# A change to a kernel

A Trainium2 kernel in raw Bass. Each change is traced through the code before it is run; then its result is given, and at the end why.

## The inputs

From the reference program:

~~~python
D_MODEL = 1024
BATCH = 1
SEQ = 256
DEPTH = 2
HEAD_DIM = 64
GLA_WIDTH = D_MODEL // 4
GLA_HEADS = GLA_WIDTH // HEAD_DIM
GLA_GATE_RANK = 16
GLA_GATE_TAU = 16.0
GLA_CHUNK = 16
SSD_WIDTH = D_MODEL // 2
SSD_HEADS = SSD_WIDTH // HEAD_DIM
SSD_GROUPS = 2
SSD_HEADS_PER_GROUP = SSD_HEADS // SSD_GROUPS
SSD_STATE = 64
SSD_CONV = 4
SSD_CHUNK = 64
SSD_XBC = SSD_WIDTH + 2 * SSD_GROUPS * SSD_STATE
RWKV_WIDTH = D_MODEL // 4
RWKV_HEADS = RWKV_WIDTH // HEAD_DIM
RWKV_DECAY_RANK = 64
RWKV_A_RANK = 64
RWKV_GATE_RANK = 128
RWKV_GN_EPS = 64e-5
MIX_WIDTH = GLA_WIDTH + SSD_WIDTH + RWKV_WIDTH
GLA_SPLITS = (GLA_WIDTH, GLA_WIDTH, GLA_WIDTH, GLA_WIDTH, GLA_GATE_RANK)
SSD_SPLITS = (SSD_WIDTH, SSD_XBC, SSD_HEADS)
RWKV_SPLITS = (RWKV_WIDTH, RWKV_WIDTH, RWKV_WIDTH, RWKV_DECAY_RANK, RWKV_A_RANK, RWKV_GATE_RANK)
GLA_COLS = sum(GLA_SPLITS)
SSD_COLS = sum(SSD_SPLITS)
RWKV_COLS = sum(RWKV_SPLITS)
N_IN = GLA_COLS + SSD_COLS + RWKV_COLS
N_EXPERTS = 16
TOP_K = 2
~~~

The reference program's inputs, by name, type and shape:

~~~text
x: float32 [1, 256, 1024]
w_in: float32 [2, 1024, 3352]
gla_w_alpha: float32 [2, 16, 256]
gla_b_alpha: float32 [2, 256]
gla_norm_g: float32 [2, 64]
ssd_conv_w: float32 [2, 4, 768]
ssd_conv_b: float32 [2, 768]
ssd_dt_bias: float32 [2, 8]
ssd_A_log: float32 [2, 8]
ssd_D: float32 [2, 8]
ssd_norm_g: float32 [2, 512]
rwkv_mu: float32 [2, 1024]
rwkv_w0: float32 [2, 256]
rwkv_w2: float32 [2, 64, 256]
rwkv_a0: float32 [2, 256]
rwkv_a2: float32 [2, 64, 256]
rwkv_g2: float32 [2, 128, 256]
rwkv_k_k: float32 [2, 256]
rwkv_k_a: float32 [2, 256]
rwkv_r_k: float32 [2, 4, 64]
rwkv_ln_g: float32 [2, 256]
rwkv_ln_b: float32 [2, 256]
w_out: float32 [2, 1024, 1024]
ln1_g: float32 [2, 1024]
ln1_b: float32 [2, 1024]
router_w: float32 [1024, 16]
router_b: float32 [16]
exp_w_gate: float32 [2, 16, 1024, 512]
exp_w_up: float32 [2, 16, 1024, 512]
exp_w_down: float32 [2, 16, 512, 1024]
ln2_g: float32 [2, 1024]
ln2_b: float32 [2, 1024]
~~~

## The kernel

This version passes the check below. Parts that the changes do not touch are left out, as marked.

~~~python
from contextlib import ExitStack
import concourse.bass as bass
import numpy as np
from concourse import mybir
ALU = mybir.AluOpType
ACT = mybir.ActivationFunctionType
AX = mybir.AxisListType
F32 = mybir.dt.float32
P = 128
HALF = 64
def hybrid_trunk(nc: bass.Bass, t: dict, out: bass.AP):
    L, D, N_IN = t["w_in"].shape
    S = t["x"].shape[1]
    TT = S // P
    KD = D // P
    NE = t["exp_w_gate"].shape[1]
    FF = t["exp_w_gate"].shape[3]
    FB = FF // P
    GW = t["gla_w_alpha"].shape[2]
    RANK = t["gla_w_alpha"].shape[1]
    SW = t["ssd_norm_g"].shape[1]
    SH = t["ssd_D"].shape[1]
    RW = t["rwkv_w0"].shape[1]
    HD = t["gla_norm_g"].shape[1]
    NH = GW // HD
# ... lines 26 to 30 left out
    CH = 64
    NC = S // CH
# ... lines 33 to 43 left out
    SL = 64
# ... lines 45 to 62 left out
    def expert_loads(l):
        def gate_up(e):
            for h in range(2):
                for kind in ("gate", "up"):
                    src = t[f"exp_w_{kind}"][l, e].rearrange("(p k) f -> p k f", k=KD)
                    yield f"{kind}{e}", h, [(halved(src, h), 0)]
        def down(e):
            src = t["exp_w_down"][l, e].rearrange("(p b) n -> p b n", b=FB)
# ... lines 71 to 84 left out
    slot_of, before, landed = [], [], []
    seen, holds, at = [0] * (NSLOT + MORE), [None] * (NSLOT + MORE), 0
# ... lines 87 to 93 left out
        at = (at + 1) % len(cycle)
# ... lines 95 to 100 left out
    for name, per in (("ssd_conv_w", TAPS * XB), ("ssd_conv_b", XB), ("rwkv_mu", 8), ("rwkv_w0", 2), ("rwkv_a0", 2),
                      ("rwkv_k_k", 2), ("rwkv_k_a", 2), ("rwkv_r_k", 2), ("gla_b_alpha", 2), ("ssd_norm_g", 4),
                      ("gla_norm_g", 1)):
        rows[name] = (n_rows, per)
        n_rows += L * per
    with ExitStack() as ctx:
        def sb(name, shape, dt=F32):
            return ctx.enter_context(nc.sbuf_tensor(name, shape, dt))
# ... lines 109 to 113 left out
        class Chain:
            def __init__(self, name):
                self.sem, self.n = ctx.enter_context(nc.semaphore(name)), 0
            def add(self, ins):
                ins.then_inc(self.sem, 1)
                self.n += 1
            def join(self, eng):
                eng.wait_ge(self.sem, self.n)
        bank = [ctx.enter_context(nc.psum_tensor(f"bank{i}", [P, 512], F32)) for i in range(8)]
# ... lines 123 to 125 left out
        ident = sb("ident", [P, P])
        ident2 = sb("ident2", [P, HD])
# ... lines 128 to 136 stand in the diff
        om_mu = sb("om_mu", [P, L * 8])
        om_ka = sb("om_ka", [P, L * 2])
        neg_w0 = sb("neg_w0", [P, L * 2])
        neg_a0 = sb("neg_a0", [P, L * 2])
        lr_w = sb("lr_w", [P, L, RW])
        g2_w = sb("g2_w", [P, L, RW])
# ... lines 143 to 167 left out
        def mx(name, shape):
            return mixers.enter_context(nc.sbuf_tensor(name, shape, F32))
        heads = mx("heads", [P, TT, D])
        gn_vec = mx("gn_vec", [P, 2, RW])
        gla_q = mx("gla_q", [P, 2, S])
        gla_k = mx("gla_k", [P, 2, S])
        gla_kt = mx("gla_kt", [P, TT, GW])
        gla_vg = mx("gla_vg", [P, TT, 2 * GW])
        z_tm = mx("z_rows", [P, TT, SW])
        xbc = mx("xbc", [P, XB, S])
        alr = mx("alr", [RANK, S])
        dt = mx("dt", [P, TT, SH])
        da = mx("da", [P, TT, SH])
        dte = mx("dte", [P, 4, SH])
# ... lines 182 to 188 stand in the diff
        b_cm = mx("b_cm", [P, 2, S])
        k_cm = mx("k_cm", [P, 2, S])
# ... lines 191 to 199 stand in the diff
        st_gla = mx("st_gla", [P, 2, NC, HD])
        st_ssd = mx("st_ssd", [P, 4 * HD])
        bonus = mx("bonus", [P, TT, NH])
        b_tm = mx("b_tm", [P, P])
        gn = mx("gn", [P, 2, TT, NH])
        rms = mx("rms", [P, TT, NH])
# ... lines 206 to 234 left out
        STEPS = dict(t_gather=1, t_gcol=1 / GU, t_turn=1, t_scat=1,
                     v_pick=1 / GU, v_gcol=1 / GU, v_gu=1, v_he=1, v_pick_t=1, v_ylo=1,
# ... lines 237 to 248 stand in the diff
                s_x=4, s_x1=8, s_route=1, s_mu=4, s_conv=3, s_low=2, s_sq=1, s_ez=1, s_ea=1, s_g=1, s_norm=1,
                s_e=3, s_turned=5,
                s_mv=2, s_lp=10, s_xa=2, s_qk=2, s_vg=2, s_z=2, s_gln=1, s_ge=1, s_silx=3, s_dtl=1, s_seg=4,
                s_edge=1, s_xs=3, s_rssd=2, s_gnr=1, s_rgla=1, s_cat=8, s_rstd=4, s_xhi=2, s_expl=1, s_pos=1, s_prow=2).items():
            SIG[name] = Signal(name, per)
        for name, per in STEPS.items():
            SIG[name] = Signal(name, int(per * ROUNDS * NE))
        def done(name, l, n=None):
            assert n is None or 1 <= n <= SIG[name].per
            return SIG[name](l, n)
        def slot_ap(slot):
            return ring[:, slot] if slot < NSLOT else ring_more[:, slot - NSLOT]
        def inc(ins, name, by=1):
            SIG[name].given += by
            return ins.then_inc(SIG[name].sem, by)
        def last_use(l, name, h):
# ... lines 265 to 268 left out
            return {"out": "t_mix", "gate": "t_wgu", "up": "t_wgu", "down": "t_wd"}.get(kind, "t_proj"), l, n
        def vcol(name, l, b):
            at, per = rows[name]
            return vec[:, at + l * per + b:at + l * per + b + 1]
        def halves(h):
# ... lines 274 to 285 stand in the diff
            eng.wait_ge(*done("v_flag", l))
            flag = eng.value_load(crowded[0:1, 0:1], min_val=0, max_val=1)
# ... lines 288 to 310 left out
        def experts_t(pe, l, rounds):
# ... lines 312 to 371 left out
            def scatter(n):
# ... lines 373 to 375 left out
                for j in range(TT):
                    for y in (y_hi, y_lo):
                        for hf in range(2):
                            ps = slice(SL * hf, SL * hf + SL)
# ... lines 380 to 435 left out
        def experts_s(act, l, rounds):
# ... lines 437 to 446 left out
            def y_high(n):
                act.wait_ge(*st.after_last("t_wd", "t_y_more", n))
# ... lines 449 to 473 left out
        def experts_v(dve, l, rounds):
# ... lines 475 to 490 left out
            def take_hidden(n):
                dve.wait_ge(*st.after_last("t_wgu", "t_hid_more", n))
# ... lines 493 to 497 left out
            def product(n):
                dve.wait_ge(*at("s_silu", n + 1))
                if n:
                    dve.wait_ge(*st.after_last("t_wd", "t_y_more", n - 1))
# ... lines 502 to 539 left out
            turned_pick(N - 2)
# ... lines 541 to 559 stand in the diff
        def _(sp):
            for j in range(TT):
                sp.dma_start(x_tm[:, j, :], t["x"][0, tile_(j), :]).then_inc(x_loaded, 16)
            def load_rows():
                sp.wait_ge(rows_zero, 1)
                for name, (at, per) in rows.items():
                    src = t[name]
                    if name == "gla_norm_g":
                        for h in range(2):
                            sp.dma_start(vec_rows[at:at + L, h * HD:(h + 1) * HD], src).then_inc(rows_loaded, 16)
# ... lines 570 to 577 left out
            for n, (l, name, h, parts) in enumerate(loads):
# ... lines 579 to 585 left out
                for src, c in parts:
                    dst = slot_ap(slot)
                    if c is None:
                        dst = dst.rearrange("p (b x) n -> p b (x n)", b=2)
                    else:
                        dst = dst[:, :, c:c + src.shape[2]]
                    sp.dma_start(dst, src).then_inc(slot_full[slot], 16)
            sp.wait_ge(*done("v_x2", L - 1))
            for j in range(TT):
                sp.dma_start(out[0, tile_(j), :], x_tm[:, j, :]).then_inc(stored, 16)
            sp.wait_ge(stored, 16 * TT)
        @block.gpsimd
        def _(pool):
# ... lines 599 to 604 left out
            def keep(ap, base, pattern, mult, op=ALU.is_ge):
                step(G.affine_select(out=ap, in_=ap, compare_op=op, fill=0.0, base=base, pattern=pattern,
                                     channel_multiplier=mult))
# ... lines 608 to 624 left out
            step(G.tensor_copy(ident_r[:], ident[:]))
            keep(tri_incl[:], 0, [[1, P]], -1)
            keep(tri_after[:], -1, [[-1, P]], 1)
            keep(tri_before[:], -1, [[1, P]], -1)
            step(G.iota(slot_row[:], [[1, S]], base=0, channel_multiplier=0, allow_small_or_imprecise_dtypes=True))
            for h in range(2):
# ... lines 631 to 650 stand in the diff
            G.memset(unit_gain[:], 1.0).then_inc(masks_done, 1)
# ... lines 652 to 664 left out
        def _(pe):
# ... lines 666 to 671 left out
            def rows_done(m):
                rows_chain.add(m)
                rows_chain.join(pe)
# ... lines 675 to 684 left out
                    turn_tile(j, "t_x")
            def project(l, i):
# ... lines 687 to 692 left out
                dst = bank[i % 2 if i < 13 else 5]
# ... lines 694 to 714 left out
            for l in range(L):
# ... lines 716 to 722 left out
                for i in range(4):
                    proj(i)
                    if l == 0 and i == 0:
                        pe.wait_ge(rows_loaded, 16 * (len(rows) + 1))
                        T.transpose(bank[4][:, 0:P], vec_rows[:], ident[:]).then_inc(vec_turned, 1)
# ... lines 728 to 767 left out
                for src, dst, ready in ((ar_cm[:, :, 0, :], bank[7], "v_ratio"), (k_cm, bank[3], "v_kcm"),
                                        (b_cm, bank[2], "v_bcm")):
                    pe.wait_ge(*done(ready, l))
                    for j in range(TT):
                        for b in range(2):
                            m = T.transpose(dst[:, j * RW + b * P:j * RW + b * P + P], src[:, b, tile_(j)], ident[:])
# ... lines 774 to 806 stand in the diff
                    for j in range(TT):
                        n = lev * TT + j
                        pe.wait_ge(*done("v_lvl", l, n + 1))
                        if lev == 0:
# ... lines 811 to 818 stand in the diff
                    for j in range(TT):
# ... lines 820 to 847 stand in the diff
                    for h in range(NH):
                        ps, b = halves(h)
                        m = T.matmul(bank[6][ps, (b * 2 + c - 1) * HD:(b * 2 + c) * HD], a_w1[pc, j, h, 0, :],
                                     tmq[pc, j, 0, h * HD:h * HD + HD], start=True, stop=True)
                    if c == 1:
                        rows_done(m)
# ... lines 854 to 889 stand in the diff
                def from_state(q, st, name):
                    for par in range(2):
                        for c in range(1, NC):
                            pc, j = halves(c)
                            for h in (par, par + 2):
                                ps, b = halves(h)
# ... lines 896 to 912 left out
                for g in range(2):
                    ps = slice(HALF * g, HALF * g + HALF)
                    for j in range(TT):
                        m = T.matmul(bank[3][:, (j * 2 + g) * P:(j * 2 + g) * P + P], xbc[ps, 4, tile_(j)],
                                     xbc[ps, 5, tile_(j)], start=True, stop=True)
                    if g == 0:
                        rows_done(m)
                inc(m, "t_cb")
                for q in range(4):
                    pe.wait_ge(*done("v_lhs", l, q + 1))
# ... lines 923 to 931 stand in the diff
                    pe.wait_ge(*done("s_xs", l, j + 1))
# ... lines 933 to 940 left out
                for g in range(2):
                    ps = slice(HALF * g, HALF * g + HALF)
# ... lines 943 to 947 left out
                for g in range(2):
                    ps = slice(HALF * g, HALF * g + HALF)
                    m = T.matmul(bank[6][:, 4 * HD * g:4 * HD * g + 4 * HD], xbc[ps, 5, tile_(1)], st_ssd[ps, :],
                                 start=True, stop=True)
                    if g == 0:
                        rows_done(m)
                inc(m, "t_yssd")
                pe.wait_ge(*done("v_gqk", l))
                pe.wait_ge(*done("v_w", l))
                for j in range(TT):
                    for b in range(2):
# ... lines 959 to 992 stand in the diff
                    for b in (2 * i, 2 * i + 1):
                        for j in range(TT):
                            m = T.transpose(bank[i][:, (b % 2) * S + P * j:(b % 2) * S + P * j + P],
                                            heads[:, j, b * P:b * P + P], ident[:])
                    inc(m, "t_cat")
# ... lines 998 to 1021 left out
                    turn_tile(j, "t_x1")
# ... lines 1023 to 1045 left out
        def _(dve):
            c = Chain("v_chain")
            def do(ins):
                c.add(ins)
                c.join(dve)
# ... lines 1051 to 1084 left out
            def layer_norm(l, which):
                def moments(j):
                    for hf in range(2):
                        if which == 0:
                            dve.wait_ge(*done("t_mix", l, 2 * j + hf + 1))
                        else:
                            dve.wait_ge(*done("t_scat", l))
                        cs = slice(hf * 512, hf * 512 + 512)
# ... lines 1093 to 1115 left out
            for l in range(L):
# ... lines 1117 to 1147 left out
                dve.wait_ge(*done("t_lowrank", l, 4))
# ... lines 1149 to 1152 left out
                dve.wait_ge(*done("t_lowrank", l, 3))
# ... lines 1154 to 1184 left out
                dve.wait_ge(*done("t_proj", l, 8))
# ... lines 1186 to 1192 left out
                inc(V.tensor_tensor(k_cm[:], rwc[:, 2:4], b_cm[:], ALU.mult), "v_kcm")
                dve.wait_ge(*done("v_kcm", l))
                inc(V.tensor_tensor(b_cm[:], fac[1], b_cm[:], ALU.mult), "v_bcm")
                dve.wait_ge(*done("s_e", l, 3))
                inc(V.tensor_tensor(ar_cm[:, :, 1, :], rwc[:, 0:2], fac[3], ALU.mult), "v_rcm")
                dve.wait_ge(*done("t_glaz", l))
# ... lines 1199 to 1219 stand in the diff
                                              op0=ALU.min, op1=ALU.subtract))
                    for b in range(2):
                        c.add(V.tensor_tensor_scan(sc[3][:, b], scan_reset[:], sc[1][:, b], 0.0, ALU.mult, ALU.add))
                    c.join(dve)
                    anchors(sc[3][:], anchor_g)
                    inc(minus_anchor(sc[3], sc[3], anchor_g), "v_gcum")
# ... lines 1226 to 1233 left out
                def ssd_dt():
# ... lines 1235 to 1238 left out
                    inc(V.tensor_tensor(da[:], dt[:], each(ssd_small[:, 1, l, :], TT), ALU.mult), "v_da")
                def seg_operands():
                    for q in range(4):
# ... lines 1242 to 1254 stand in the diff
                    for j in range(TT):
                        n = lev * TT + j
# ... lines 1257 to 1265 stand in the diff
                            inc(V.tensor_tensor(lvl[:, j], gmat[:, j, :, 0, 0, :],
                                                each(level_mask[:, lev + 2, :], NH), ALU.mult), "v_lvl")
                    if fill:
                        fill.pop(0)()
# ... lines 1270 to 1279 stand in the diff
                dve.wait_ge(*done("t_carry", l))
                inc(V.tensor_tensor(tm_t[:].rearrange("p b c n -> p (b c) n"),
                                    bank[6][:, 0:S].rearrange("p (b n) -> p b n", n=HD), each(ident2[:], 4), ALU.add), "v_carry")
                dve.wait_ge(*done("s_e", l, 3))
# ... lines 1284 to 1290 stand in the diff
                mean = gn[:, 0].rearrange("p j h -> p (j h)")
                dev = gn[:, 1].rearrange("p j h -> p (j h)")
                yc = big[:, 0:TT * RW].rearrange("p (h n) -> p h n", n=HD)
                sq = big[:, TT * RW:2 * TT * RW].rearrange("p (h n) -> p h n", n=HD)
# ... lines 1295 to 1337 left out
                dve.wait_ge(*done("t_sssd", l))
                inc(V.tensor_copy(st_ssd[:], bank[2][:, 0:4 * HD]), "v_sssd")
                for j in range(TT):
# ... lines 1341 to 1345 left out
                    if j:
                        dve.wait_ge(*done("t_yssd", l, 3))
                        tmp = cat(sc[2][:])
                        do(V.tensor_tensor(tmp.rearrange("p (h n) -> p h n", n=HD),
                                           bank[6][:].rearrange("p (h n) -> p h n", n=HD), wide(dte[:, 3, :], HD), ALU.mult))
# ... lines 1351 to 1363 stand in the diff
                        src = dst
                    inc(V.tensor_tensor(dst, src, wide(anchor_g[:, :, 2, i], HD), ALU.mult), "v_sgla")
# ... lines 1366 to 1375 left out
                dve.wait_ge(*done("t_ygla", l))
# ... lines 1377 to 1390 left out
                dve.wait_ge(*done("t_route", l))
# ... lines 1392 to 1433 left out
                dve.wait_ge(*done("t_slots", l))
# ... lines 1435 to 1442 left out
        def _(act):
            c = Chain("s_chain")
            def do(ins):
                c.add(ins)
                c.join(act)
# ... lines 1448 to 1458 left out
            for dst, src in small:
                act.dma_start(dst, src).then_inc(small_loaded, 16)
# ... lines 1461 to 1463 left out
            for l in range(L):
                for i in range(4):
                    act.wait_ge(*done("t_x", l, i + 1))
# ... lines 1467 to 1470 left out
                for i in range(4):
                    act.wait_ge(*done("t_proj", l, i + 1))
# ... lines 1473 to 1477 left out
                def conv(i):
                    act.wait_ge(*done("t_proj", l, i + 1))
# ... lines 1480 to 1491 left out
                act.wait_ge(*done("t_lowrank", l, 1))
# ... lines 1493 to 1496 left out
                act.wait_ge(*done("t_lowrank", l, 2))
# ... lines 1498 to 1501 left out
                act.wait_ge(*done("t_lowrank", l, 3))
# ... lines 1503 to 1519 left out
                act.wait_ge(*done("v_gz", l))
# ... lines 1521 to 1523 left out
                for n, (src, dst) in enumerate(((6, tmq[:, :, 2, :]), (4, None), (7, None), (3, tmq[:, :, 1, :]),
                                                (2, tmq[:, :, 0, :]))):
                    act.wait_ge(*done("t_turned", l, n + 1))
                    if n == 1:
                        ins = A.activation(bonus[:].rearrange("p j h -> p (j h)"), bank[4][:, 0:TT * NH], ACT.Copy)
                    elif n == 2:
                        for j in range(TT):
                            ins = A.activation(a_w1[:, j, :, 0, :], bank[7][:, j * RW:j * RW + RW]
                                               .rearrange("p (h n) -> p h n", n=HD), ACT.Copy)
                    else:
                        ins = A.activation(dst, bank[src][:].rearrange("p (j c) -> p j c", j=TT), ACT.Copy)
                    inc(ins, "s_turned")
                for i, (name, dst) in enumerate((("s_qk", gla_q), ("s_qk", gla_k))):
                    act.wait_ge(*done("t_proj", l, 9 + i))
# ... lines 1538 to 1549 stand in the diff
                    inc(A.activation(gla_vg[:, i, GW:], bank[i % 2][:, GW:], ACT.Silu), "s_vg")
                def zz(i):
                    act.wait_ge(*done("t_proj", l, 13 + i))
                    inc(A.activation(z_tm[:, i], bank[5 * i][:], ACT.Silu), "s_z")
                lp(0)
                act.wait_ge(*done("v_gcum", l))
# ... lines 1556 to 1566 left out
                for j in range(TT):
                    act.wait_ge(*done("t_xa", l, j + 1))
# ... lines 1569 to 1584 left out
                for q in range(4):
                    act.wait_ge(*done("t_seg", l, q + 1))
# ... lines 1587 to 1589 left out
                act.wait_ge(*done("t_gkt", l))
                inc(A.activation(gla_kt[:], bank[3][:].rearrange("p (j c) -> p j c", j=TT), ACT.Copy), "s_gln")
                def cat_cm(n, i):
                    act.wait_ge(*done("t_cat", l, n))
# ... lines 1594 to 1615 left out
                def x1_cm(j, i):
                    act.wait_ge(*done("t_x1", l, 4 * j + i + 1))
# ... lines 1618 to 1655 left out
~~~

## The check

Each version is built for the chip and then run in the instruction-level simulator with its race detector on. The run must end, and the outputs must be finite and agree with the reference within bounds. A version can fail by a data race, a semaphore race, a deadlock, NaN or inf, wrong values, a read of memory that it has not written, or a refusal by the build. The simulator fills memory that was never written with NaN and refuses most reads of bytes that still belong to an earlier tile. The race detector takes semaphore waits and drains, with what follows from them, as order. Queue order serves between TensorE's matmuls and transposes, except in the row-tile case below; on another engine it does not order a compute instruction's write after an earlier compute instruction's read, whatever the distance. It also counts as data races, when nothing orders them, two engines on one PSUM bank and 32-partition quadrant, reads included; two matmuls from different row tiles of one tiling mode into one bank and quadrant; and two Pool instructions in which different Q7 cores both read or both write the same 16 partitions, the cores being counted from each operand's start partition. A wait on an engine's compute instruction covers its earlier compute instructions. Most reads of SBUF or PSUM bytes last written under another tensor's name are refused, padding included.

## Change 1, to the kernel above

~~~diff
--- before.py
+++ after.py
@@ -128,9 +128,9 @@
         head_ones = sb("head_ones", [P, P])
         tri_incl = sb("tri_incl", [P, P])
         tri_after = sb("tri_after", [P, P])
-        chunk_mask = sb("chunk_mask", [P, 2, P])
-        level_mask = sb("level_mask", [P, 6, P])
-        level0_tm = sb("level0_tm", [P, P])
+        chunk_mask = sb("chunk_mask", [P, 2, CH])
+        level_mask = sb("level_mask", [P, 6, CH])
+        level0_tm = sb("level0_tm", [P, CH])
         scan_reset = sb("scan_reset", [P, S])
         vec_rows = sb("vec_rows", [P, P])
         vec = sb("vec", [P, n_rows])
@@ -182,7 +182,7 @@
         big = mx("big", [P, 16 * S])
         rwc = big[:, 0:8 * S].rearrange("p (b s) -> p b s", b=8)
         fac = [big[:, (8 + 2 * i) * S:(10 + 2 * i) * S].rearrange("p (b s) -> p b s", b=2) for i in range(4)]
-        gmat = big[:].rearrange("p (t h x y s) -> p t h x y s", t=TT, h=NH, x=2, y=2)
+        gmat = big[:, 8 * S:16 * S].rearrange("p (t h x y s) -> p t h x y s", t=TT, h=NH, x=2, y=2)
         sc = [mx(f"sc{i}", [P, 2, S]) for i in range(4)]
         tmq = mx("tmq", [P, TT, 3, RW])
         a_w1 = mx("a_w1", [P, TT, NH, 2, HD])
@@ -191,9 +191,12 @@
         ar_cm = mx("ar_cm", [P, 2, 2, S])
         anchor = mx("anchor", [P, 2, 3, NC])
         anchor_g = mx("anchor_g", [P, 2, 3, NC])
-        inv = mx("inv", [P, TT, NH, P])
-        inv_t = mx("inv_t", [P, TT, NH, P])
-        lvl = mx("lvl", [P, TT, NH, P])
+        inv = mx("inv", [P, TT, NH, CH])
+        inv_t = mx("inv_t", [P, TT, NH, CH])
+        lvl = mx("lvl", [P, TT, NH, CH])
+        seg_a = mx("seg_a", [P, 2, 4, P])
+        seg_b = mx("seg_b", [P, 2, 4, P])
+        xdt_tm = mx("xdt_rows", [P, TT, SW])
         tm_t = mx("tm_t", [P, 2, 2, HD])
         g_tm = mx("g_rows", [P, TT, RW])
         st_rw = mx("st_rw", [P, 2, NC, HD])
@@ -237,12 +240,12 @@
                      s_xg=1, s_silu=1, s_yhi=1)
         BOTH = ("t_wgu", "t_wd", "t_pos", "t_prow", "s_pos", "s_prow", "v_prow")
         for name, per in dict(
-                t_x=4, t_x1=8, t_proj=14, t_lowrank=4, t_turned=5, t_pair=8, t_ltm=2, t_mv=2, t_lp=10, t_inv=10, t_xa=2,
+                t_x=4, t_x1=8, t_proj=14, t_lowrank=4, t_turned=5, t_pair=2, t_ltm=1, t_mv=2, t_lp=10, t_inv=10, t_xa=2,
                 t_q=1, t_carry=1, t_srw=3, t_yrw=1, t_glaz=1, t_ssd_tm=3, t_edge=1, t_cb=1, t_seg=4, t_yssd=3,
-                t_sssd=1, t_gkt=1, t_gsc=2, t_sgla=1, t_ygla=1, t_cat=4, t_mix=4, t_route=1, t_slots=1, t_wgu=2 * NE, t_wd=2 * NE,
+                t_sssd=1, t_gkt=1, t_gsc=1, t_sgla=1, t_ygla=1, t_cat=4, t_mix=4, t_route=1, t_slots=1, t_wgu=2 * NE, t_wd=2 * NE,
                 t_pos=1, t_prow=2, t_hid_more=NE * (ROUNDS - 1), t_y_more=NE * (ROUNDS - 1),
                 v_proj=8, v_gates=2, v_ssmax=1, v_decay=1, v_ratio=1, v_bonus=1, v_kcm=1, v_bcm=1, v_rcm=1,
-                v_pair=8, v_inv0=2, v_lvl=10, v_inv=10, v_q=1, v_carry=1, v_srw=3, v_gz=1, v_gcum=1, v_gqk=1,
+                v_pair=4, v_inv0=2, v_lvl=10, v_inv=10, v_q=1, v_carry=1, v_srw=3, v_gz=1, v_gcum=1, v_gqk=1,
                 v_dt=1, v_da=1, v_lhs=4, v_w=4, v_xdt=2, v_xw=1, v_sssd=1, v_yssd=2,
                 v_gsc=2, v_sgla=3, v_gnvar=1, v_glasum=1, v_heads=3, v_var=4, v_x1=2, v_logit=1,
                 v_sel=1, v_flag=1, v_xlo=2, v_prow=2, v_x2=2,
@@ -274,12 +277,23 @@
             return slice(HALF * (h % 2), HALF * (h % 2) + HALF), h // 2
         def tile_(j):
             return slice(P * j, P * j + P)
+        def half(c):
+            return slice(HALF * c, HALF * c + HALF)
+        def chunk(j, c):
+            return slice(P * j + CH * c, P * j + CH * c + CH)
+        def col(i):
+            return slice(CH * i, CH * i + CH)
+        def by_row(h):
+            return 2 * (h % 2) + h // 2
         def each(ap, n):
             return ap.unsqueeze(1).to_broadcast([P, n, ap.shape[-1]])
         def wide(ap, n):
             return ap.unsqueeze(2).to_broadcast([P, ap.shape[1], n])
         V, A, T, G = nc.vector, nc.scalar, nc.tensor, nc.gpsimd
         block = ctx.enter_context(nc.Block())
+        pair_bank = ((bank[6], bank[7]), (bank[4], bank[5]))
+        srw_bank = (7, 2, 7)
+        sgla_bank = (2, 3, 2)
         CROWD = SL + 0.5
         b_hid, b_turn, b_y = (bank[4], bank[5]), bank[6], bank[7]
         def two_ways(eng, l, emit):
@@ -541,19 +555,19 @@
             product(N - 1)
             y_low(N - 1)
             turned_pick(N - 1)
-        def seg_in(q, i):
-            return sc[q][:].rearrange("p b s -> p (b s)")[:, tile_(i)]
+        def seg_in(q):
+            return sc[q][:].rearrange("p b s -> p (b s)")
         def seg_w4(q):
-            return (lvl, inv)[q // 2][:, q % 2]
+            return (seg_a, seg_b)[q // 2][:, q % 2]
         def seg_w(q, i):
             return seg_w4(q)[:, i, :]
         def xdt(j):
-            return inv_t[:, j].rearrange("p h s -> p (h s)")
+            return xdt_tm[:, j]
         xw = b_cm[:].rearrange("p b s -> p (b s)")
-        def gsc4(j):
-            return sc[j][:].rearrange("p b s -> p (b s)").rearrange("p (h s) -> p h s", h=NH)
+        def gsc4(r):
+            return sc[r][:, 0].rearrange("p (h s) -> p h s", h=NH)
         def gsc(j, h):
-            return gsc4(j)[:, h, :]
+            return gsc4(h % 2)[:, 2 * j + h // 2, :]
         def cat_gain(l, b):
             return vcol("gla_norm_g", l, 0) if b < 2 else vcol("ssd_norm_g", l, b - 2) if b < 6 else unit_gain[:]
         @block.sync
@@ -631,20 +645,21 @@
                 step(G.iota(slot_col[SL * h:SL * h + SL, :], [[SL, ROUNDS]], base=0, channel_multiplier=1,
                             allow_small_or_imprecise_dtypes=True))
             step(G.memset(g_col[0:SL], 1.0))
-            for i in range(2):
-                m = chunk_mask[:, i, :].rearrange("p (b c) -> p b c", b=2)
-                keep(m, 0, [[-CH, 2], [0, CH]], 1)
-                keep(m, i - 1, [[CH, 2], [1, CH]], -1)
+            for c in range(2):
+                for i in range(2):
+                    keep(chunk_mask[half(c), i, :], i - 1, [[1, CH]], -1)
             for j in range(6):
-                m, nb = 2 ** j, P // 2 ** (j + 1)
+                m, nb = 2 ** j, CH // 2 ** (j + 1)
                 v = level_mask[:, j, :].rearrange("p (b h i) -> p b h i", h=2, i=m)[:, :, 1, :]
                 step(G.memset(v, 1.0))
-                keep(v, 0, [[-2 * m, nb], [0, m]], 1)
-                keep(v, m - 1, [[2 * m, nb], [0, m]], -1)
+                for c in range(2):
+                    keep(v[half(c)], 0, [[-2 * m, nb], [0, m]], 1)
+                    keep(v[half(c)], m - 1, [[2 * m, nb], [0, m]], -1)
             v = level0_tm[:].rearrange("p (b h) -> p b h", h=2)
             step(G.memset(v[:, :, 1], 0.0))
-            keep(v[:, :, 0], -1, [[-2, P // 2]], 1)
-            keep(v[:, :, 0], 1, [[2, P // 2]], -1)
+            for c in range(2):
+                keep(v[half(c), :, 0], -1, [[-2, CH // 2]], 1)
+                keep(v[half(c), :, 0], 1, [[2, CH // 2]], -1)
             step(G.memset(scan_reset[:].rearrange("p (c i) -> p c i", i=CH)[:, :, 0], 0.0))
             for ap, value in ((ln_shift, 15 * float(np.log(2.0))), (eps_ln, EPS), (eps_gn, GN_EPS)):
                 step(G.memset(ap[:], value))
@@ -774,33 +789,33 @@
                     inc(m, "t_turned")
                 proj(9)
                 pe.wait_ge(*done("v_rcm", l))
-                for u in range(TT * NH):
-                    j, h = divmod(u, NH)
-                    ps, b = halves(h)
-                    if u < 2:
+                for j in range(TT):
+                    if j == 0:
                         pe.wait_ge(*done("s_turned", l, 3))
                     else:
-                        pe.wait_ge(*done("v_pair", l, u - 1))
-                    for i, src in enumerate((b_cm, k_cm)):
-                        m = T.matmul(bank[6 + u % 2][:, 2 * P * i:2 * P * i + 2 * P], src[ps, b, tile_(j)],
-                                     ar_cm[ps, b, :, tile_(j)], start=True, stop=True)
+                        pe.wait_ge(*done("v_gz", l))
+                    for b in range(2):
+                        for x, src in enumerate((b_cm, k_cm)):
+                            for r in range(2):
+                                for c in range(2):
+                                    m = T.matmul(pair_bank[j][r][half(c), (2 * b + x) * P:(2 * b + x) * P + P],
+                                                 src[half(r), b, chunk(j, c)], ar_cm[half(r), b, :, chunk(j, c)],
+                                                 start=True, stop=True)
                     inc(m, "t_pair")
                 pe.wait_ge(*done("s_turned", l, 5))
-                for par in range(2):
-                    for j in range(TT):
-                        for h in (par, par + 2):
-                            ps, b = halves(h)
-                            m = T.matmul(bank[2 + j][:, tile_(h)], ar_cm[ps, b, 0, tile_(j)], b_cm[ps, b, tile_(j)],
-                                         start=True, stop=True)
-                        if par:
-                            inc(m, "t_ltm")
-                    if not par:
-                        rows_done(m)
-                for j in range(TT):
-                    pe.wait_ge(*done("v_pair", l, NH * (j + 1)))
+                for j in range(TT):
+                    for b in range(2):
+                        for r in range(2):
+                            for c in range(2):
+                                m = T.matmul(bank[2 + r][half(c), col(2 * j + b)], ar_cm[half(r), b, 0, chunk(j, c)],
+                                             b_cm[half(r), b, chunk(j, c)], start=True, stop=True)
+                inc(m, "t_ltm")
+                for j in range(TT):
+                    pe.wait_ge(*done("v_pair", l, 2 * (j + 1)))
                     for h in range(NH):
-                        m = T.matmul(bank[4][:, j * RW + h * HD:j * RW + h * HD + HD], gmat[:, j, h, 1, 0, :],
-                                     tmq[:, j, 2, h * HD:h * HD + HD], start=True, stop=True)
+                        for c in range(2):
+                            m = T.matmul(bank[6][half(c), col(NH * j + h)], gmat[half(c), j, by_row(h), 1, 0, :],
+                                         tmq[half(c), j, 2, col(h)], start=True, stop=True)
                     inc(m, "t_mv")
                 proj(10)
                 for lev in range(5):
@@ -811,8 +826,10 @@
                             pe.wait_ge(*done("v_inv0", l, j + 1))
                         else:
                             pe.wait_ge(*done("v_inv", l, n - 1))
-                        for h in range(NH):
-                            m = T.matmul(bank[2 + j][:, tile_(h)], lvl[:, j, h, :], inv[:, j, h, :], start=True, stop=True)
+                        for i in range(NH):
+                            for c in range(2):
+                                m = T.matmul(bank[2 + j][half(c), col(i)], lvl[half(c), j, i, :], inv[half(c), j, i, :],
+                                             start=True, stop=True)
                         inc(m, "t_lp")
                     if lev == 0:
                         proj(11)
@@ -820,28 +837,32 @@
                         n = lev * TT + j
                         pe.wait_ge(*done("s_lp", l, n + 1))
                         if lev == 0:
-                            pe.wait_ge(*done("s_mv", l, j + 1))
-                            pe.wait_ge(*done("v_gz", l))
-                        for h in range(NH):
-                            m = T.matmul(bank[4 + j][:, tile_(h)], lvl[:, j, h, :], inv_t[:, j, h, :], start=True, stop=True)
+                            pe.wait_ge(*done("s_mv", l))
+                        for i in range(NH):
+                            for c in range(2):
+                                m = T.matmul(bank[4 + j][half(c), col(i)], lvl[half(c), j, i, :], inv_t[half(c), j, i, :],
+                                             start=True, stop=True)
                         if lev < 4:
-                            for h in range(NH):
-                                m = T.matmul(bank[6 + j][:, tile_(h)], inv_t[:, j, h, :], lvl[:, j, h, :],
-                                             start=True, stop=True)
+                            for i in range(NH):
+                                for c in range(2):
+                                    m = T.matmul(bank[6 + j][half(c), col(i)], inv_t[half(c), j, i, :], lvl[half(c), j, i, :],
+                                                 start=True, stop=True)
                         inc(m, "t_inv")
                 for j in range(TT):
                     pe.wait_ge(*done("v_inv", l, 9 + j))
                     for h in range(NH):
-                        m = T.matmul(bank[2 + j][:, tile_(h)], inv_t[:, j, h, :],
-                                     a_w1[:, j, h].rearrange("p a b -> p (a b)"), start=True, stop=True)
+                        for c in range(2):
+                            m = T.matmul(bank[2 + j][half(c), tile_(h)], inv_t[half(c), j, by_row(h), :],
+                                         a_w1[half(c), j, h].rearrange("p a b -> p (a b)"), start=True, stop=True)
                     inc(m, "t_xa")
                 proj(12)
                 pe.wait_ge(*done("s_xa", l))
-                for h in range(NH):
-                    ps, b = halves(h)
-                    for j in range(TT):
-                        m = T.matmul(bank[4][ps, (j * 2 + b) * P:(j * 2 + b) * P + P], a_w1[:, j, h, 0, :],
-                                     gmat[:, j, h, 0, 1, :], start=True, stop=True)
+                for j in range(TT):
+                    for h in range(NH):
+                        ps, b = halves(h)
+                        for c in range(2):
+                            m = T.matmul(bank[(4, 3)[c]][ps, col(2 * j + b)], a_w1[half(c), j, h, 0, :],
+                                         gmat[half(c), j, by_row(h), 0, 1, :], start=True, stop=True)
                 inc(m, "t_q")
                 for c in (1, 2):
                     pc, j = halves(c)
@@ -854,36 +875,32 @@
                 inc(m, "t_carry")
                 for j in range(TT):
                     for h in range(NH):
-                        o = bank[5][:, j * RW + h * HD:j * RW + h * HD + HD]
-                        T.matmul(o, gmat[:, j, h, 0, 1, :], a_w1[:, j, h, 1, :], start=(j == 0 and h == 0), stop=False,
-                                 skip_group_check=True)
-                        T.matmul(o, gmat[:, j, h, 1, 1, :], tmq[:, j, 2, h * HD:h * HD + HD], start=False, stop=False,
-                                 skip_group_check=True)
+                        for x, src in enumerate((a_w1[:, j, h, 1, :], tmq[:, j, 2, col(h)])):
+                            for c in range(2):
+                                T.matmul(bank[5][half(c), col(NH * j + h)], gmat[half(c), j, by_row(h), x, 1, :], src[half(c)],
+                                         start=(j == 0 and h == 0 and x == 0), stop=False, skip_group_check=True)
                 def carried(c, h):
                     ps, b = halves(h)
-                    return bank[7][ps, (c * 2 + b) * HD:(c * 2 + b) * HD + HD]
-                for c in (0, 2, 1):
-                    pc, j = halves(c)
+                    return bank[srw_bank[c]][ps, (c * 2 + b) * HD:(c * 2 + b) * HD + HD]
+                for cs in ((0, 1), (2,)):
                     for h in range(NH):
                         hs = slice(h * HD, h * HD + HD)
-                        T.matmul(carried(c, h), tmq[pc, j, 0, hs], a_w1[pc, j, h, 1, :], start=(c == 0 and h < 2), stop=False,
-                                 skip_group_check=True)
-                        m = T.matmul(carried(c, h), tmq[pc, j, 1, hs], tmq[pc, j, 2, hs], start=False, stop=(c == 0),
+                        for c in cs:
+                            pc, j = halves(c)
+                            T.matmul(carried(c, h), tmq[pc, j, 0, hs], a_w1[pc, j, h, 1, :], start=(c < 2 and h < 2), stop=False,
                                      skip_group_check=True)
-                    if c == 1:
-                        inc(m, "t_srw")
-                    else:
-                        rows_done(m)
+                        for c in cs:
+                            pc, j = halves(c)
+                            m = T.matmul(carried(c, h), tmq[pc, j, 1, hs], tmq[pc, j, 2, hs], start=False, stop=(c == 0),
+                                         skip_group_check=True)
+                inc(m, "t_srw")
                 pe.wait_ge(*done("v_carry", l))
                 for c in (1, 2):
                     pe.wait_ge(*done("v_srw", l, c))
-                    for par in range(2):
-                        for h in (par, par + 2):
-                            ps, b = halves(h)
-                            m = T.matmul(carried(c, h), tm_t[ps, b, c - 1, :], st_rw[ps, b, c, :], start=False, stop=True,
-                                         skip_group_check=True)
-                        if not par:
-                            rows_done(m)
+                    for h in range(NH):
+                        ps, b = halves(h)
+                        m = T.matmul(carried(c, h), tm_t[ps, b, c - 1, :], st_rw[ps, b, c, :], start=False, stop=True,
+                                     skip_group_check=True)
                     inc(m, "t_srw")
                 pe.wait_ge(*done("v_q", l))
                 pe.wait_ge(*done("v_srw", l))
@@ -923,9 +940,7 @@
                     if q == 3:
                         pe.wait_ge(*done("s_seg", l, 1))
                     dst = bank[(4, 6, 7, 4)[q]]
-                    for i in range(4):
-                        m = T.matmul(dst[:, tile_(i)], seg_in(q, i), tri_incl[:], start=True, stop=True)
-                    inc(m, "t_seg")
+                    inc(T.matmul(dst[:], tri_after[:], seg_in(q), start=True, stop=True), "t_seg")
                 proj(13)
                 for j in range(TT):
                     pe.wait_ge(*done("v_w", l, 2 * j + 2))
@@ -959,34 +974,29 @@
                         m = T.transpose(bank[3][:, j * GW + b * P:j * GW + b * P + P], gla_k[:, b, tile_(j)], ident[:])
                 inc(m, "t_gkt")
                 pe.wait_ge(*done("s_seg", l))
-                for par in range(2):
-                    for j in range(TT):
-                        for h in (par, par + 2):
-                            ps, b = halves(h)
-                            m = T.matmul(bank[(4, 7)[j]][:, tile_(h)], gla_k[ps, b, tile_(j)], gla_q[ps, b, tile_(j)],
-                                         start=True, stop=True)
-                        if par:
-                            inc(m, "t_gsc")
-                    if not par:
-                        rows_done(m)
+                for j in range(TT):
+                    for b in range(2):
+                        for r in range(2):
+                            for c in range(2):
+                                m = T.matmul(bank[(4, 7)[r]][half(c), col(2 * j + b)], gla_k[half(r), b, chunk(j, c)],
+                                             gla_q[half(r), b, chunk(j, c)], start=True, stop=True)
+                inc(m, "t_gsc")
                 pe.wait_ge(*done("s_gln", l))
                 for c in range(NC - 1):
                     pc, j = halves(c)
                     for h in range(NH):
                         ps, b = halves(h)
                         hs = slice(h * HD, h * HD + HD)
-                        m = T.matmul(bank[2][ps, (c * 2 + b) * HD:(c * 2 + b) * HD + HD], gla_kt[pc, j, hs],
+                        m = T.matmul(bank[sgla_bank[c]][ps, (c * 2 + b) * HD:(c * 2 + b) * HD + HD], gla_kt[pc, j, hs],
                                      gla_vg[pc, j, hs], start=True, stop=True)
-                    if c < NC - 2:
-                        rows_done(m)
                 inc(m, "t_sgla")
                 pe.wait_ge(*done("s_z", l))
-                for j in range(TT):
-                    pe.wait_ge(*done("v_gsc", l, j + 1))
+                pe.wait_ge(*done("v_gsc", l))
+                for j in range(TT):
                     for h in range(NH):
-                        hs = slice(h * HD, h * HD + HD)
-                        T.matmul(bank[5][:, j * GW + h * HD:j * GW + h * HD + HD], gsc(j, h), gla_vg[:, j, hs],
-                                 start=(j == 0 and h == 0), stop=False, skip_group_check=True)
+                        for c in range(2):
+                            T.matmul(bank[5][half(c), col(NH * j + h)], gsc(j, h)[half(c)], gla_vg[half(c), j, col(h)],
+                                     start=(j == 0 and h == 0), stop=False, skip_group_check=True)
                 pe.wait_ge(*done("v_sgla", l))
                 from_state(gla_q, st_gla, "t_ygla")
                 def heads_cm(i):
@@ -1199,21 +1209,24 @@
                 for b in range(2):
                     ins = V.tensor_scalar(sc[1][:, b], bank[5][:, b * S:b * S + S], vcol("gla_b_alpha", l, b), None, ALU.add)
                 inc(ins, "v_gz")
-                for u in range(TT * NH):
-                    j, h = divmod(u, NH)
-                    dve.wait_ge(*done("t_pair", l, u + 1))
-                    inc(V.tensor_tensor(gmat[:, j, h].rearrange("p x y s -> p x (y s)"),
-                                        bank[6 + u % 2][:].rearrange("p (x z) -> p x z", x=2),
-                                        each(chunk_mask[:].rearrange("p y s -> p (y s)"), 2), ALU.mult), "v_pair")
-                for j in range(TT):
-                    dve.wait_ge(*done("v_pair", l, NH * (j + 1)))
+                for j in range(TT):
+                    dve.wait_ge(*done("t_pair", l, j + 1))
+                    for r in range(2):
+                        inc(V.tensor_tensor(gmat[:, j, 2 * r:2 * r + 2].rearrange("p b x y s -> p (b x) (y s)"),
+                                            pair_bank[j][r][:].rearrange("p (q z) -> p q z", q=4),
+                                            each(chunk_mask[:].rearrange("p y s -> p (y s)"), 4), ALU.mult), "v_pair")
+                dve.wait_ge(*done("t_ltm", l))
+                for r in range(2):
+                    c.add(V.tensor_tensor(inv[:, :, 2 * r:2 * r + 2], bank[2 + r][:, 0:2 * P].rearrange("p (t b s) -> p t b s", t=TT, b=2),
+                                          level0_tm[:].unsqueeze(1).unsqueeze(1).to_broadcast([P, TT, 2, CH]), ALU.mult))
+                c.join(dve)
+                for j in range(TT):
+                    dve.wait_ge(*done("v_pair", l, 2 * (j + 1)))
                     c.add(V.tensor_tensor(inv_t[:, j], gmat[:, j, :, 0, 0, :], each(level_mask[:, 0, :], NH), ALU.mult))
                     inc(V.tensor_tensor(lvl[:, j], gmat[:, j, :, 0, 0, :], each(level_mask[:, 1, :], NH), ALU.mult), "v_lvl")
-                    dve.wait_ge(*done("t_ltm", l, j + 1))
-                    do(V.tensor_tensor(inv[:, j], bank[2 + j][:].rearrange("p (h s) -> p h s", h=NH),
-                                       each(level0_tm[:], NH), ALU.mult))
-                    do(V.tensor_tensor(inv_t[:, j], inv_t[:, j], each(ident[:], NH), ALU.add))
-                    inc(V.tensor_tensor(inv[:, j], inv[:, j], each(ident[:], NH), ALU.add), "v_inv0")
+                    c.add(V.tensor_tensor(inv[:, j], inv[:, j], each(ident2[:], NH), ALU.add))
+                    c.join(dve)
+                    inc(V.tensor_tensor(inv_t[:, j], inv_t[:, j], each(ident2[:], NH), ALU.add), "v_inv0")
                 def gla_cum():
                     dve.wait_ge(*done("s_ge", l))
                     do(V.scalar_tensor_tensor(out=cat(sc[1][:]), in0=cat(sc[1][:]), scalar=0.0, in1=cat(sc[2][:]),
@@ -1242,13 +1255,9 @@
                         if q == 0:
                             dve.wait_ge(*done("v_gqk", l))
                             dve.wait_ge(*done("v_da", l))
-                        for i in range(4):
-                            j, h = q // 2, 4 * (q % 2) + i
-                            ins = V.tensor_scalar(seg_in(q, i), tri_after[:], da[:, j, h:h + 1], None, ALU.mult)
-                            if i < 3:
-                                c.add(ins)
-                        c.join(dve)
-                        inc(ins, "v_lhs")
+                        j, h = q // 2, 4 * (q % 2)
+                        inc(V.tensor_tensor(seg_in(q).rearrange("p (h s) -> p h s", h=4), each(tri_incl[:], 4),
+                                            da[:, j, h:h + 4].unsqueeze(2).to_broadcast([P, 4, P]), ALU.mult), "v_lhs")
                 gla_cum()
                 fill = [ssd_dt, gla_qk, seg_operands]
                 for lev in range(5):
@@ -1257,9 +1266,9 @@
                         dve.wait_ge(*done("t_inv", l, n + 1))
                         if lev < 4:
                             c.add(V.tensor_tensor(inv[:, j], inv[:, j],
-                                                  bank[6 + j][:].rearrange("p (h s) -> p h s", h=NH), ALU.add))
+                                                  bank[6 + j][:, 0:NH * CH].rearrange("p (h s) -> p h s", h=NH), ALU.add))
                         ins = V.tensor_tensor(inv_t[:, j], inv_t[:, j],
-                                              bank[4 + j][:].rearrange("p (h s) -> p h s", h=NH), ALU.add)
+                                              bank[4 + j][:, 0:NH * CH].rearrange("p (h s) -> p h s", h=NH), ALU.add)
                         c.join(dve)
                         inc(ins, "v_inv")
                         if lev < 4:
@@ -1270,10 +1279,11 @@
                 for f in fill:
                     f()
                 dve.wait_ge(*done("t_q", l))
-                for j in range(TT):
-                    ins = V.tensor_tensor(ar_cm[:, :, 1, tile_(j)], ar_cm[:, :, 1, tile_(j)],
-                                          bank[4][:, j * S:j * S + S].rearrange("p (b s) -> p b s", b=2), ALU.add)
-                    if j == 0:
+                for i in range(2):
+                    r_cm = ar_cm[:, :, 1, :].rearrange("p b (j c s) -> p j b c s", j=TT, c=2)[:, :, :, i, :]
+                    ins = V.tensor_tensor(r_cm, r_cm, bank[(4, 3)[i]][:, 0:2 * P].rearrange("p (j b s) -> p j b s", j=TT, b=2),
+                                          ALU.add)
+                    if i == 0:
                         c.add(ins)
                 c.join(dve)
                 inc(ins, "v_q")
@@ -1284,7 +1294,7 @@
                 for i in range(NC - 1):
                     dve.wait_ge(*done("t_srw", l, i + 1))
                     inc(V.tensor_tensor(st_rw[:, :, i + 1, :],
-                                        bank[7][:, i * P:i * P + P].rearrange("p (b n) -> p b n", b=2),
+                                        bank[srw_bank[i]][:, i * P:i * P + P].rearrange("p (b n) -> p b n", b=2),
                                         wide(anchor[:, :, 2, i], HD), ALU.mult), "v_srw")
                 dve.wait_ge(*done("t_yrw", l))
                 y = bank[5][:].rearrange("p (h n) -> p h n", n=HD)
@@ -1351,13 +1361,13 @@
                         do(V.tensor_tensor(o, o, tmp, ALU.add))
                     inc(V.tensor_tensor(o, o, zj, ALU.mult), "v_yssd")
                 dve.wait_ge(*done("t_seg", l))
-                for j in range(TT):
-                    dve.wait_ge(*done("t_gsc", l, j + 1))
-                    inc(V.tensor_tensor(gsc4(j), bank[(4, 7)[j]][:].rearrange("p (h s) -> p h s", h=NH),
+                dve.wait_ge(*done("t_gsc", l))
+                for r in range(2):
+                    inc(V.tensor_tensor(gsc4(r), bank[(4, 7)[r]][:, 0:NH * CH].rearrange("p (h s) -> p h s", h=NH),
                                         each(chunk_mask[:, 1, :], NH), ALU.mult), "v_gsc")
                 dve.wait_ge(*done("t_sgla", l))
                 for i in range(NC - 1):
-                    src = bank[2][:, i * P:i * P + P].rearrange("p (b n) -> p b n", b=2)
+                    src = bank[sgla_bank[i]][:, i * P:i * P + P].rearrange("p (b n) -> p b n", b=2)
                     dst = st_gla[:, :, i + 1, :]
                     if i:
                         do(V.tensor_tensor(dst, src, st_gla[:, :, i, :], ALU.add))
@@ -1538,12 +1548,12 @@
                     inc(A.activation(dst[:], bank[i][:].rearrange("p (b s) -> p b s", b=2), ACT.Copy), name)
                 act.wait_ge(*done("t_mv", l))
                 for j in range(TT):
-                    inc(A.activation(a_w1[:, j, :, 1, :], bank[4][:, j * RW:j * RW + RW].rearrange("p (h n) -> p h n", n=HD),
+                    inc(A.activation(a_w1[:, j, :, 1, :], bank[6][:, j * RW:j * RW + RW].rearrange("p (h n) -> p h n", n=HD),
                                      ACT.Copy), "s_mv")
                 def lp(lev):
                     for j in range(TT):
                         act.wait_ge(*done("t_lp", l, lev * TT + j + 1))
-                        inc(A.activation(lvl[:, j], bank[2 + j][:].rearrange("p (h s) -> p h s", h=NH), ACT.Copy), "s_lp")
+                        inc(A.activation(lvl[:, j], bank[2 + j][:, 0:NH * CH].rearrange("p (h s) -> p h s", h=NH), ACT.Copy), "s_lp")
                 def vg(i):
                     act.wait_ge(*done("t_proj", l, 11 + i))
                     A.activation(gla_vg[:, i, 0:GW], bank[i % 2][:, 0:GW], ACT.Copy)
~~~

### Trace

1. Hunks in order.
- Masks: `chunk_mask`, `level_mask`, `level0_tm` narrow from 128 to CH=64 columns.
- `gmat` shrinks to `big[:, 8*S:16*S]`. `inv`, `inv_t`, `lvl` halve. New: `seg_a`, `seg_b`, `xdt_tm`.
- Counts: `t_pair` 8→2, `t_ltm` 2→1, `t_gsc` 2→1, `v_pair` 8→4.
- Helpers and bank tables: `pair_bank`, `srw_bank=(7,2,7)`, `sgla_bank=(2,3,2)`. The aliases `seg_in`, `seg_w4`, `xdt`, `gsc` are redefined.
- Pool: masks are built per half.
- PE: pair, ltm, mv, lp, inv, xa, q, the bank 5 local products, srw, seg, gsc, sgla and the GLA local products are now 64-row matmuls, except seg, which becomes one full matmul. Several `rows_done` are removed.
- DVE and ACT: the reads follow the new layouts.

2. Masks. `keep(chunk_mask[half(c), i, :], i - 1, [[1, CH]], -1)` keeps s - p + i - 1 >= 0, with p counted inside the half: strict for i=0, inclusive for i=1. The printed `iota(slot_col[SL * h:...], base=0)` is consistent with a local channel count. Level j: m=2^j, nb=64/2m, so j=5 gives nb=1, m=32. Rows 2mb..2mb+m-1 and the upper-half columns remain, as before. The Pool writes at start partition 64 change which core works, but they go through `step`, whose body is left out; it has to order a full memset before a later select already.

3. `gmat` size: 8*256=2048 columns = 2*4*2*2*64. Its bytes hold `fac`. `v_rcm` reads `fac[3]`; PE waits for `v_rcm` before t_pair, and DVE waits for t_pair before it writes `gmat`. That orders the overwrite after the last printed read.

4. Pair. For j=0, row tile r goes only to bank 6+r; for j=1, only to bank 4+r. Output columns are (2b+x)*128 + (y,s), and DVE views the bank as four groups of 128 into `gmat[:, j, 2r:2r+2]`. Head h=2b+r lies at 2r+b = `by_row(h)`. Bank 4 was read at s_turned 2, bank 7 at 3, bank 6 at 1, and bank 5 by v_gz: all are waited for. Counts: `v_pair` is 2 after j=0 and 4 after j=1, matching `2 * (j + 1)`.

5. ltm, mv. Bank 2+r gets row tile r only, after s_turned 5. DVE reads columns 0:256 as (t b s), matching `col(2*j+b)`. mv writes bank 6 from row c to half c. The earlier pair writes there, row 0 into half 1, are ordered by t_pair → v_pair → PE. ACT reads bank 6 for s_mv, and PE waits for full s_mv before t_inv writes bank 6. Bank 5's v_gz wait was moved to pair j=1, so its removal at lev 0 loses nothing.

6. Inverse loop. n runs 0,1 (lev 0), 4,5 (lev 2), 8,9 (lev 4). lp writes bank 2+j after `v_inv0` j+1 or `v_inv` n-1. `v_inv0` follows DVE's joined read of banks 2 and 3. All of these products are row c into half c. `c.join(dve)` stands between the write of `inv` and the add, and between the two `inv_t` writes. Closed.

7. xa, q, carry. q puts c=0 in bank 4 and c=1 in bank 3, each from a single row tile. Bank 3 was read by s_xa, waited in full. DVE's `r_cm` view selects chunk i with (j b s), matching `col(2*j+b)`. Its three free dimensions fit the "three 3-D patterns" of tensor_tensor if the partition is not counted. Carry keeps its join between c=1 and c=2.

8. RWKV local products: row c into half c of bank 5. `start` is set once per c at j=0,h=0,x=0. The Trainium skill's PSUM page says such a clear covers the bank on the written quadrants, so each half is cleared once and later columns overwrite first. Does the later `from_state` collide, since it takes rows by head parity? Between them stands `inc(m, "t_srw")`; DVE waits for it before v_srw 1, and PE waits for v_srw. A wait on a later PE instruction covers the bank 5 products. Closed here.

9. srw: c=0,2 use row 0, bank 7; c=1 uses row 1, bank 2. Starts for c<2 and h<2 clear each bank half once. The state products come from row `ps` after v_srw 1 and 2, hence after t_srw 1. They go to their own half only. Closed.

10. seg: lhsT `tri_after`, rhs `tri_incl*da`, 512 columns: the same sum over k as before. `v_lhs` q=0 waits for v_gqk and v_da before overwriting `sc[0..3]`. The new `seg_a`, `seg_b` and `xdt_tm` take over the aliases' roles; their writers are the existing exp, v_w and v_xdt instructions, left out. The tensor sizes per partition change by +12288-6144-2304 = +3840 bytes; the total cannot be formed.

11. gsc: bank 4 from row 0, bank 7 from row 1, after s_seg. sgla: bank 2 takes c=0,2 (row 0); bank 3 takes c=1 (row 1) after s_gln. DVE reads column i*128 of `sgla_bank[i]`. v_gsc is waited in full before `gsc(j,h)` is read. All close.

12. GLA local products are now
`T.matmul(bank[5][half(c), col(NH * j + h)], gsc(j, h)[half(c)], gla_vg[half(c), j, col(h)], ...)`.
Trips: (j=0,h=0,c=0) is row tile 0 to partitions 0-63; (0,0,1) is row 64 to 64-127; the last, (1,3,1), is row 64 to 64-127. Next come `pe.wait_ge(*done("v_sgla", l))` and `from_state(gla_q, st_gla, "t_ygla")`. Does that wait order them, as in step 8?

13. v_sgla is given by DVE after waits for t_seg, t_gsc and t_sgla. t_sgla is incremented before the local products, and those carry no increment. DVE's wait on t_ygla comes after v_sgla. So v_sgla can be full while the local products are still in flight.

14. `from_state` opens straight with `for par`, `for c in range(1, NC)`, `pc, j = halves(c)`, `for h in (par, par + 2)`, `ps, b = halves(h)`; no join precedes its first matmul. That matmul line is left out, but DVE takes the result from bank 5, q is split by `ps` (contraction rows) and the chunk's output half is `pc`. First trip: par=0, c=1, h=0, so ps=0-63 and pc=64-127: row tile 0 into bank 5, quadrants 2 and 3.

15. The local writes to those quadrants come from row tile 64, also with 64 rows and 64 columns, hence the same tiling mode. The TensorE queue does not order across row tiles, and the PSUM page lists two TensorE writes from different row tiles of one mode into one bank × quadrant as a collision. In the old code the local product contracted all 128 partitions, so it was of another mode and no join was needed. The `rows_done` that the parity loop is built for can separate par=0 from par=1, but not the local products from par=0.

16. Forecast: layouts, counts and the other banks trace through. The fault met first is the bank 5 pair in the GLA output: local products of row tile 64 against `from_state`'s row tile 0 at c=1, with only v_sgla between them. It is independent of schedule, since no semaphore path exists. It rests on one inferred line, the destination inside `from_state`. A data race report is expected.

Verdict before the run: it fails with a data race (chance of passing: 10 in 100).

### Result

The version failed with a data race.

~~~text
PsumBankConflict: PSUM bank conflict (core 0): PE WRITE(bank5) and the earlier PE WRITE(bank5) both use PSUM bank 5, partitions 64-95, and nothing orders them: the earlier instruction is PE instruction #737 and engine PE is only synchronized with PE instructions through #721. PSUM collision: two Tensor Engine matmuls from different row tiles (stationary operands at SBUF partitions 64 and 0, tiling mode 64x64) write the same PSUM bank quadrant (partitions 64-127 and 64-127) without ordering. The PE array runs different row tiles of one tiling mode concurrently; on trn2 this is NRT error 1004 (PSUM_COLLISION) at 4 or more fp32 columns per matmul and silently wrong sums at 1-2 columns.
Prior Instruction I-1561 :  PE Matmult out=[dt.float32@bank5_set+33216:[[512, 64], [1, 64]]] in=[dt.float32@gla_vg_set+66240:[[1024, 64], [1, 64]], dt.float32@sc1_set+32960:[[512, 64], [1, 64]]] start_tensor_calc=False stop_tensor_calc=False tile_size=(64, 64) tile_position=(64, 64) 
Current Instruction I-1563 :  PE Matmult wait:S[v_sgla]>=3 out=[dt.float32@bank5_set+32768:[[512, 64], [1, 64]]] in=[dt.float32@st_gla_set+64:[[512, 64], [1, 64]], dt.float32@gla_q_set+64:[[512, 64], [1, 64]]] start_tensor_calc=False stop_tensor_calc=False tile_size=(64, 64) tile_position=(0, 64) 
~~~

## Trying a fix

Steps 12 to 15 found this. I-1561 is the last GLA local product (row tile 64, partitions 64-127 of bank 5); I-1563 is the first `from_state` matmul (row tile 0, same quadrants), waiting only for `v_sgla` 3. A completion wait on I-1561 must stand between them.

~~~diff
--- before.py
+++ after.py
@@ -996,6 +996,7 @@
                     for h in range(NH):
                         for c in range(2):
-                            T.matmul(bank[5][half(c), col(NH * j + h)], gsc(j, h)[half(c)], gla_vg[half(c), j, col(h)],
-                                     start=(j == 0 and h == 0), stop=False, skip_group_check=True)
+                            m = T.matmul(bank[5][half(c), col(NH * j + h)], gsc(j, h)[half(c)], gla_vg[half(c), j, col(h)],
+                                         start=(j == 0 and h == 0), stop=False, skip_group_check=True)
+                rows_done(m)
                 pe.wait_ge(*done("v_sgla", l))
                 from_state(gla_q, st_gla, "t_ygla")
~~~

`rows_done(m)` increments the chain on the last local product and makes PE wait for it, which covers all earlier ones, so `from_state` starts with bank 5 quiet. The chain counts itself and no `Signal` total changes. The RWKV output already has such a wait through `t_srw` and `v_srw`. What remains is a fault hidden behind this one: a value error in a new layout, or an ordering across layers in left-out lines. Chance of passing: 85 in 100.

The patched version passed the check.

The run confirms that waiting on the last local product orders the split products before `from_state`, and no further fault shows in the check; the patched version was not run on a chip. It cures the fault: `rows_done(m)` adds a real completion wait, and the split into 64-row products stays. Given up is the overlap of those products with the first matmuls of `from_state`. The printed lines show no other place to mend.

## Why change 1 failed

The deciding rule is in the message and on the PSUM page: different row tiles of one tiling mode must not write one bank and quadrant unordered. Before the change the local products contracted all 128 partitions, so they were not in the mode of `from_state`, and TensorE queue order served. A chip could be harmed where the two matmuls overlap in time: the PSUM page measured error 1004 at 4 or more fp32 columns, and this output has 64.

The trace in hindsight. The forecast was right, and steps 13 to 15 decided it. Step 14 inferred the left-out matmul inside `from_state`, and the message settles its bank, row tile and half. Step 2 leaned on the left-out body of `step`, step 7 left open whether `r_cm` with its three free dimensions fits the instruction, and step 10 left open the writers of the new tensors and the space total; the patched version, which leaves those lines unchanged, passes, which settles them for the check. Step 8's contrast, where `t_srw` and `v_srw` do order bank 5, also stands in that version.

To carry over. When full 128-row matmuls are split into 64-row tiles, check each bank and quadrant against the matmuls before and after them from another row tile of the same tiling mode, and follow the wait between the two back to an increment on the last of the earlier matmuls or on a later TensorE compute instruction, not on one before it.
